# A change to a kernel

A Trainium2 kernel in raw Bass. Each change is traced through the code before it is run; then its result is given, and at the end why.

## The inputs

From the reference program:

~~~python
D_MODEL = 1024
BATCH = 1
SEQ = 512
DEPTH = 1
DEC_BATCH = 8
DEC_SEQ = 1
PAST_LEN = 2048
PAGE_SIZE = 128
EPS = 1e-6
POOL_WINDOWS = (2, 4, 8, 16)
N_POOL_GROUPS = len(POOL_WINDOWS)
D_POOL = D_MODEL
POOL_GROUP = D_POOL // N_POOL_GROUPS
POOL_HIST = max(POOL_WINDOWS) - 1
ATT_GROUPS = ((128, 1), (512, 4), (2048, 16))
N_ATT_GROUPS = len(ATT_GROUPS)
N_SLOTS = 8
HEAD_DIM = 64
N_HEADS = N_ATT_GROUPS * N_SLOTS
D_ATT = N_HEADS * HEAD_DIM
D_ATT_OUT = N_SLOTS * HEAD_DIM
D_FF = 2816
CONV_W = 3
D_IN = D_POOL + 3 * D_ATT + 2 * D_MODEL
IN_SPLITS = (D_POOL, D_POOL + D_ATT, D_POOL + 2 * D_ATT, D_POOL + 3 * D_ATT, D_POOL + 3 * D_ATT + D_MODEL)
kernel_name = 'hybrid_pool_dilated_attn_convffn_step'
_drawn_inputs = setup_inputs
def setup_inputs(seed: int = 0) -> dict:
    key = jax.random.key(seed)
    ks = jax.random.split(key, 28)
    f32 = jnp.float32
    def nrm(k, shape, s=1.0):
        return jax.random.normal(k, shape, f32) * s
    def gain(k):
        return 1.0 + nrm(k, (DEPTH, D_MODEL), 0.05)
    L = [min(win, PAST_LEN) for win, _ in ATT_GROUPS]
    return {
        'x_prompt': nrm(ks[0], (BATCH, SEQ, D_MODEL)),
        'x_sample': nrm(ks[1], (DEC_BATCH, DEC_SEQ, D_MODEL)),
        'c_prompt': nrm(ks[2], (BATCH, D_MODEL)),
        'c_sample': nrm(ks[3], (DEC_BATCH, D_MODEL)),
        'cache_k_w128': nrm(ks[4], (DEPTH, DEC_BATCH, L[0], N_SLOTS, HEAD_DIM)),
        'cache_v_w128': nrm(ks[5], (DEPTH, DEC_BATCH, L[0], N_SLOTS, HEAD_DIM)),
        'cache_k_w512': nrm(ks[6], (DEPTH, DEC_BATCH, L[1], N_SLOTS, HEAD_DIM)),
        'cache_v_w512': nrm(ks[7], (DEPTH, DEC_BATCH, L[1], N_SLOTS, HEAD_DIM)),
        'cache_k_w2048': nrm(ks[8], (DEPTH, DEC_BATCH, L[2], N_SLOTS, HEAD_DIM)),
        'cache_v_w2048': nrm(ks[9], (DEPTH, DEC_BATCH, L[2], N_SLOTS, HEAD_DIM)),
        'state_pool': nrm(ks[10], (DEPTH, DEC_BATCH, POOL_HIST, D_POOL)),
        'state_conv': nrm(ks[11], (DEPTH, DEC_BATCH, CONV_W - 1, 2 * D_FF)),
        'w_ada': nrm(ks[12], (DEPTH, D_MODEL, 6 * D_MODEL), 0.5 * D_MODEL ** -0.5),
        'b_ada': nrm(ks[13], (DEPTH, 6 * D_MODEL), 0.01),
        'g_pre_mix': gain(ks[14]),
        'g_post_mix': gain(ks[15]),
        'g_pre_ffn': gain(ks[16]),
        'g_post_ffn': gain(ks[17]),
        'w_in': nrm(ks[18], (DEPTH, D_MODEL, D_IN), D_MODEL ** -0.5),
        'w_pool_map': nrm(ks[19], (DEPTH, N_POOL_GROUPS, POOL_GROUP, POOL_GROUP), POOL_GROUP ** -0.5),
        'pool_scale': 1.0 + nrm(ks[20], (DEPTH, D_POOL), 0.1),
        'w_proj_pool': nrm(ks[21], (DEPTH, D_POOL, D_MODEL), D_POOL ** -0.5),
        'w_proj_att': nrm(ks[22], (DEPTH, D_ATT_OUT, D_MODEL), D_ATT_OUT ** -0.5),
        'w_out': nrm(ks[23], (DEPTH, D_MODEL, D_MODEL), D_MODEL ** -0.5),
        'w_up': nrm(ks[24], (DEPTH, D_MODEL, 2 * D_FF), D_MODEL ** -0.5),
        'w_conv': nrm(ks[25], (DEPTH, CONV_W, 2 * D_FF), CONV_W ** -0.5),
        'b_conv': nrm(ks[26], (DEPTH, 2 * D_FF), 0.01),
        'w_down': nrm(ks[27], (DEPTH, D_FF, D_MODEL), D_FF ** -0.5),
    }
def setup_inputs(seed=0):
    import zlib
    import numpy as np
    out = dict(_drawn_inputs(seed))
    spreads = {}
    factors = {'b_ada': 3.604, 'g_post_mix': 4.027, 'g_post_ffn': 4.133, 'b_conv': 8.0}
    for name, (base, spread) in spreads.items():
        noise = np.random.default_rng([zlib.crc32(name.encode()), seed]).standard_normal(out[name].shape)
        drawn = base * np.exp(spread * noise) if base else spread * noise
        out[name] = jnp.asarray(drawn.astype(out[name].dtype))
    for name, factor in factors.items():
        out[name] = (out[name] * factor).astype(out[name].dtype)
    return out
~~~

## The kernel

This version passes the check below. Parts that the changes do not touch are left out, as marked.

~~~python
from contextlib import ExitStack
import concourse.bass as bass
from concourse import mybir
F32 = mybir.dt.float32
F32R = mybir.dt.float32r
BF16 = mybir.dt.bfloat16
ALU = mybir.AluOpType
ACT = mybir.ActivationFunctionType
AX_X = mybir.AxisListType.X
P = 128
D = 1024
KT = D // P
TP = 512
NB = 8
TC = TP + NB
HALF = TC // 2
NS, HD = 8, 64
DA = NS * HD
DILS = (1, 4, 16)
NG = len(DILS)
WINS = tuple(P * d for d in DILS)
PAIRS = NS // 2
NR = 4
POOL_HIST = 15
FF = 2816
FT = FF // P
EPS = 1e-6
NEG = -1e30
BIG = 3e38
NADA = 6 * KT
MC = NB + 1
PROMPT = NB
BLK = 8
RAW = 4
UW = BLK * P
TAIL = POOL_HIST + NB
PRW = 32 - NS + NB * 32
CONV_TAIL = 2 + NB
NU = 15
STEPS = 8
TURN = [
# ... lines 42 to 47 left out
ADA = [(2 * j, 8 + 2 * j) for j in range(4)] + [(4 * c, 4 * c + 2) for c in range(4, 12)]
SADA = 8
OADA = SADA + PAIRS
FIRST, MIDDLE = SADA // 2, OADA // 2
LATE = 12 - MIDDLE
UNITS = (
# ... lines 54 to 57 left out
N = {u: n for n, u in enumerate(UNITS)}
MID = [("map", 0), ("map", 1)] + [("pp", q) for q in range(8)] + [("pa", q) for q in range(4)]
SUMS = (
# ... lines 61 to 64 left out
SUM = {s: i for i, s in enumerate(SUMS)}
PLACE = {0: 0, 1: 1, 2: 2}
for n in range(3, len(UNITS)):
    if UNITS[n] == ("up", 0, 1):
        PLACE[n] = 3
# ... lines 70 to 73 left out
LAST = {n: max(m for m in PLACE if m < n and PLACE[m] == PLACE[n]) for n in PLACE if any(PLACE[m] == PLACE[n] for m in PLACE if m < n)}
LAST_ROWS = [(0, slice(0, D // 2)), (0, slice(D // 2, D)), (1, slice(0, D)), (2, slice(0, D)), (3, slice(0, D // 2)), (3, slice(D // 2, D))]
SPLITS = sorted(PLACE)
SPLIT = {n: i for i, n in enumerate(SPLITS)}
def tiles(x):
    return x.rearrange("(k p) n -> p k n", p=P)
def unit_cols(n):
    return 6 * P if UNITS[n][0] == "down" and UNITS[n][2] == 2 else UW
def program(nc, ins, outs):
# ... lines 83 to 85 left out
    scratch = nc.dram_tensor("sample_qkv", (3 * NG, NB, DA), F32, kind="Internal").ap()
    with ExitStack() as ctx:
        def sem(name):
            return ctx.enter_context(nc.semaphore(name))
        def psum(name, shape):
            return ctx.enter_context(nc.psum_tensor(name, shape, F32))
        top = [2048]
        def region(nbytes):
            at = top[0]
            top[0] = at + (nbytes + 31) // 32 * 32
            assert top[0] <= 229344, top[0]
            return at
        def put(name, shape, dt, at):
            return nc.alloc_sbuf_tensor_at(name, [P, *shape], dt, offset=at)
        def new(name, shape, dt=F32):
            n = 2 if dt == BF16 else 4
            for s in shape:
                n *= s
            return put(name, shape, dt, region(n))
        FULL = KT * TC * 4
        r_act = region(2 * FULL)
# ... lines 107 to 114 left out
        w_lo = [new(f"w_lo{i}", [UW], F32R) for i in range(2)]
        r_ff = top[0]
        r_z = region(2 * FULL)
        thp, tha = put("thp", [KT, TC], F32, r_z), put("tha", [KT, TC], F32, r_z + FULL)
# ... lines 119 to 121 left out
        r_u = region(FULL)
        uT = put("uT", [KT, TC], F32, r_u)
        mix_hi, mix_lo = act_hi, act_lo
        mix_rows = put("mix_rows", [4, D], F32, r_u)
        r_att = region(9 * TC * 4)
        qkvT = put("qkvT", [9, TC], F32, r_att)
        r_o = region(2 * PAIRS * TC * 4)
        o_hi, o_lo = put("o_hi", [PAIRS, TC], F32R, r_o), put("o_lo", [PAIRS, TC], F32R, r_o + PAIRS * TC * 4)
        ada_rows = new("ada_rows", [4, P])
        r_ada = region(4 * UW * 4)
        vec_rows = put("vec_rows", [3, P], F32, r_ada)
        hist_rows = put("hist_rows", [D], F32, r_ada + 2048)
        AW = KT * 2 * P * 4
        r_more = top[0]
        vN = new("vN", [NG, 4, P])
        kN = new("kN", [2, 4, P])
        assert r_more + AW <= top[0]
        ada_raw = [put(f"ada_first{i}", [KT // 2, 4 * P], F32, at)
                   for i, at in enumerate((r_act, r_act + AW, r_o, r_o + AW, r_att, r_att + AW, r_more, r_ada + AW))]
        ada_raw += [put(f"ada_mid{i}", [KT // 2, 4 * P], F32, r_ada + AW * i) for i in range(2)]
        ada_raw += [put(f"ada_last{i}", [KT // 2, 4 * P], F32, at + AW * (i % 2)) for i, at in enumerate((r_att, r_att, r_o, r_o, r_z, r_z, r_z + FULL, r_z + FULL))]
        def ada_slot(s):
            return ada_raw[s if s < SADA else 2 if s == SADA else 8 + s % 2 if s < OADA else 10 + (s - OADA) % 8]
        r_s = top[0]
        w_hi.append(put("w_hi2", [UW], F32R, r_more))
        w_lo.append(put("w_lo2", [UW], F32R, r_more + UW * 4))
        w_hi.append(put("w_hi3", [UW], F32R, r_ada + 8192))
        w_lo.append(put("w_lo3", [UW], F32R, r_ada + 8192 + UW * 4))
        S = new("S", [2, 2, 256])
        PT = new("PT", [2, 512])
        oU = new("oU", [2, TP])
        mask = new("mask", [4, P], BF16)
        region(1600)
        x_sq = put("x_sq", [2, D], F32, r_s)
        sq, ssq = put("sq", [2, TC], F32, r_s), put("ssq", [TC], F32, r_s + 2 * TC * 4)
        mixb, un = put("mixb", [2, TC], F32, r_s + 3 * TC * 4), put("un", [4, TP], F32, r_s + 3 * TC * 4)
        x_new_sq = put("x_new_sq", [2, D], F32, r_s)
        r_pw = region(2 * (16 + TP) * 4)
        pw = put("pw", [2, 16 + TP], F32, r_pw)
        mod = new("mod", [NADA, MC])
        siluT = new("siluT", [KT * MC + 32 - MC])
        own_head, own_sample = new("own_head", [NS]), new("own_sample", [NB])
        vec = new("vec", [3 * 88])
        a_m, a_f, gg_m, gg_f = (new(n, [KT, MC]) for n in ("a_m", "a_f", "gg_m", "gg_f"))
        ident, ones = new("ident", [P]), new("ones", [1])
        smpT = new("smpT", [PAIRS, 9, NB])
        u_tail = new("u_tail", [KT, TAIL])
        hist_sum = new("hist_sum", [KT, NB])
        inv_count = new("inv_count", [16])
        eps = new("eps", [1])
        nrm, x_sum, xn_sum = new("nrm", [6, 4 + NB]), new("x_sum", [5]), new("xn_sum", [4])
        mixS, sSq, sSum = new("mixS", [KT, NB]), new("sSq", [KT, NB]), new("sSum", [NB])
        ind4 = new("ind4", [2, 4])
        near = new("near", [TP])
        stat = new("stat", [2, 2, 2, 4])
        picked, stat_t = new("picked", [16, 4]), new("stat_t", [4, 2, 2])
        gap, wgt, share = new("gap", [2, 2, 4]), new("wgt", [2, 2, 4]), new("share", [2, 2, 4])
        total, rtotal = new("total", [2, 4]), new("rtotal", [2, 4])
        small = new("small", [KT, NB])
        seed = new("seed", [14])
        slots = [put(f"cached{i}", [4, DA], F32, at)
                 for i, at in enumerate((r_ada, r_ada + 8192, r_att, r_att + 8192, r_u, r_u + 8192))]
        kS = [slots[i] for i in (0, 1, 2, 3, 0, 1)]
        qB = [put(f"qB{i}", [4, DA], F32, r_more + 8192 * i) for i in range(2)]
# ... lines 186 to 208 left out
        hu_tail = put("hu_tail", [2 * FT, CONV_TAIL], F32, r_pw)
        conv_rows = put("conv_rows", [2 * NB, P], F32, r_ada)
        cst = put("cst", [2, NB * 2 * FT], F32, r_ada + 8192)
        hu_rows = put("hu_rows", [CONV_TAIL, P], F32, r_cv)
        acc = [psum("acc0", [P, 2, 512]), psum("acc1", [P, 2, 512])]
        psS = psum("psS", [P, 1024])
        psT = psum("psT", [P, 1024])
        psA, psM, psE = psS[:, 256:384], psS[:, 768:896], psS[:, 928:992]
        psO = psT[:, 512:768]
        psA_first, psM_first = ([psS[:, at + P * i:at + P * (i + 1)] for i in range(2)] for at in (0, 512))
        psR = acc[0][:, 0, 400:400 + 4 + NB]
        psA_late = [psS[:, 512 * (c % 2):512 * (c % 2) + P] if c < LATE - 1 else psT[:, 512:512 + P] for c in range(LATE)]
        psM_late = [psT[:, P * (c % 2):P * (c % 2 + 1)] for c in range(LATE)]
        def sums_of(c):
            return psA_first[c % 2] if c < FIRST else psA if c < MIDDLE else psA_late[c - MIDDLE]
        def turned_of(c):
            x = psM_first[c % 2] if c < FIRST else psM if c < MIDDLE else psM_late[c - MIDDLE]
            return x.rearrange("p (a b c) -> p a b c", a=2, b=2)[:, :, :, 0:MC]
        def four_tiles(x, c):
            lo, hi = ADA[c]
            return x[:, lo:lo + 2 * (hi - lo)].rearrange("p (a b) -> p a b", a=2)[:, :, 0:2]
        accv = [a[:, :, 0:HALF] for a in acc]
        psX, psN = psT[:, 512:1024], [psS[:, 512:1024], psT[:, 0:512]]
        rs_p, rs_s1 = psT[:, 0:TP], psT[:, TP:TP + NB]
        rs_s = nrm[:, 5, 4:].unsqueeze(1).to_broadcast([P, KT, NB])
        def halves(x):
            return x.rearrange("p (a b) -> p a b", a=2)
        def by_class(x):
            return x.rearrange("p (r a i) -> p a i r", r=NR, a=2)
        def in_time(x):
            return x.rearrange("p a (i r) -> p a i r", r=NR)
        def blk(x, i):
            return x[:, i * P:(i + 1) * P]
        def cls(x, r):
            return x[:, r * (TC // NR):r * (TC // NR) + P]
# ... lines 244 to 287 left out
        hu_turned, hu_rowed, y_turned, ys_turned, y_ready, ys_ready, y_out = (
            sem(x) for x in ("hu_turned", "hu_rowed", "y_turned", "ys_turned", "y_ready", "ys_ready", "y_out"))
        silu_zeroed, copy_done, rows_done = sem("silu_zeroed"), sem("copy_done"), sem("rows_done")
        block = ctx.enter_context(nc.Block())
        def done(eng, u):
            eng.wait_ge(unit_done, N[u] + 1)
        def evacuated(eng, s):
            eng.wait_ge(acc_free[SUM[s] % 2], SUM[s] // 2 + 1)
        @block.sync
        def _(sp):
            def unit(u, src):
                n = N[u]
                if n >= RAW and n - RAW in SPLIT:
                    sp.wait_ge(lo_ready, SPLIT[n - RAW] + 1)
                elif n >= RAW:
                    sp.wait_ge(unit_done, n - RAW + 1)
                sp.dma_start(raw[:, n % RAW, 0:unit_cols(n)].rearrange("p (k n) -> p k n", n=src.shape[-1]), src).then_inc(raw_full[n % RAW], 16)
            def block_of(w, at, cols=P):
                return tiles(w)[:, :, at:at + cols]
            def ada_load(s):
# ... lines 308 to 333 left out
            def shifted(g, kv):
                j, n = ((4, 1016), (16, 1022), (89, 736))[g]
                a = caches[g][kv][0].rearrange("b l s d -> b (l s d)")[:, DA:]
                o = outs["new"][g][kv][1][0].rearrange("b l s d -> b (l s d)")[:, 0:(WINS[g] - 1) * DA]
                return tuple(x.rearrange("b (e j n) -> b e j n", e=16, n=n) for x in (o, a)), j
            def copy(g, j):
                for kv in range(2):
                    (o, a), _ = shifted(g, kv)
                    sp.dma_start(o[:, :, j:j + 1, :], a[:, :, j:j + 1, :]).then_inc(copy_done, 16)
            def rows_of(p, g, kv):
                o = outs["new"][g][kv][0][0, 0].rearrange("t s d -> t (s d)")[:, (p + PAIRS) * P - DA:(p + PAIRS + 1) * P - DA]
                return o.rearrange("(i r) c -> i r c", r=NR) if g else o
            def store_v(p, g):
                sp.wait_ge(v_nat, p * NG + g + 1)
                sp.dma_start(rows_of(p, g, 1), vN[:, g, :, :] if g else vN[:, 0, 3, :]).then_inc(v_out[g], 16)
            def store_k(p, g):
                i = p * NG + g
                sp.wait_ge(k_nat, i + 1)
                sp.dma_start(rows_of(p, g, 0), kN[:, i % 2, :, :] if g else kN[:, i % 2, 0, :]).then_inc(k_out[i % 2], 16)
# ... lines 353 to 357 left out
            rows = lambda x: x.rearrange("a (m c) -> (a m) c", c=P)
            sp.dma_start(vec_rows[0:48, 0, :], rows(ins["b_ada"])).then_inc(vec_loaded, 16)
            for i, n in enumerate(("g_pre_mix", "g_post_mix", "g_pre_ffn", "g_post_ffn", "pool_scale")):
                sp.dma_start(vec_rows[48 + 8 * i:56 + 8 * i, 0, :], rows(ins[n])).then_inc(vec_loaded, 16)
            wc = rows(ins["w_conv"][0])
            sp.dma_start(vec_rows[0:88, 1, :], wc[0:88, :]).then_inc(vec_loaded, 16)
            sp.dma_start(vec_rows[0:44, 2, :], wc[88:132, :]).then_inc(vec_loaded, 16)
            sp.dma_start(vec_rows[44:88, 2, :], rows(ins["b_conv"])).then_inc(vec_loaded, 16)
            def pair_unit(n):
                _, p, k = UNITS[n]
                if k < 9:
                    g, part = divmod(k, 3)
                    at = p * P + (D + part * NG * DA + g * DA)
                elif k < 11:
                    at = p * 2 * P + (k - 9) * P
                else:
                    at = p * 2 * P + (D + 3 * NG * DA + (k - 11) // 2 * D + (k - 11) % 2 * P)
                unit(UNITS[n], block_of(w_in, at))
# ... lines 376 to 382 left out
            def cached(i, kv):
                g, h = divmod(i, 2)
                return caches[g][kv][0, 4 * h:4 * h + 4].rearrange("b (i e) s d -> i b e (s d)", e=DILS[g])[:, :, 0, :]
            def load_k(i):
                if i < 2:
                    sp.wait_ge(ada_done, OADA - 1 + i)
                if i == 2:
                    done(sp, ("map", 0, 0))
                if i >= 4:
                    sp.wait_ge(score_sum, i - 3)
                sp.dma_start(kS[i][:, :, :], cached(i, 0)).then_inc(kS_full[i % 4], 16)
            def load_v(i):
                if i < 2:
                    sp.wait_ge(prod_done, i + 3)
                else:
                    sp.wait_ge(score_sum, i + 1)
                sp.dma_start(vS[i][:, :, :], cached(i, 1)).then_inc(vS_full, 16)
# ... lines 400 to 436 left out
            def proj_pool(i):
                unit(("pp", i, 0), block_of(ins["w_proj_pool"][0], i * P))
            def proj_att(i):
                unit(("pa", i, 0), tiles(ins["w_proj_att"][0])[:, :, i * 2 * P:(i + 1) * 2 * P])
# ... lines 441 to 529 left out
            sp.dma_start(outs["y"][1].rearrange("b t n -> (b t) n"), ys_rows[0:NB, :]).then_inc(y_out, 16)
            sp.wait_ge(y_out, 16 * (len(LAST_ROWS) + 1))
            sp.wait_ge(rows_done, 16 * (2 + CONV_TAIL))
            sp.wait_ge(new_rows, 16 * 2 * NG)
# ... lines 534 to 542 left out
            def step(ins_):
                n[0] += 1
                ins_.then_inc(pool_step, 1)
                pool.wait_ge(pool_step, n[0])
# ... lines 547 to 607 left out
        def _(act):
            def split(n):
                if n not in SPLIT:
                    return
                act.wait_ge(raw_full[n % RAW], 16 * (n // RAW + 1))
                if n in LAST:
                    act.wait_ge(unit_done, LAST[n] + 1)
                if n == 2:
                    act.wait_ge(ada_done, SADA - 1)
                act.activation(w_hi[PLACE[n]][:, 0:unit_cols(n)], raw[:, n % RAW, 0:unit_cols(n)], ACT.Copy).then_inc(hi_ready, 1)
            def free(s):
                return acc_free[SUM[s] % 2]
            def of(s):
                return accv[SUM[s] % 2]
# ... lines 622 to 630 left out
            act.wait_ge(xs_turned, 1)
            act.activation(xsT[:, :, :], acc[0][:, 1, 256:256 + KT * NB].rearrange("p (a b) -> p a b", a=KT), ACT.Copy).then_inc(xs_out, 1)
            act.wait_ge(vec_turned, 1)
            act.activation(vec[:, :], acc[1][:, 1, 0:3 * 88], ACT.Copy).then_inc(vec_out, 1)
            def root(n):
                c = slice(0, 5 if n == 1 else 4 + NB)
                act.wait_ge(mean_ready, n)
                act.activation(nrm[:, 1, c], nrm[:, 0, c], ACT.Sqrt).then_inc(std_ready, 1)
# ... lines 639 to 651 left out
            def turned_weights(p, j):
                t = p * STEPS + j
                act.wait_ge(turned, t + 1)
                if t >= 2:
                    act.wait_ge(valued, t // 2)
                src, dst = (x.rearrange("p (h c n) -> p h c n", h=2, c=2)[:, :, 1 if j == 0 else 0:2, :] for x in (psT[:, 0:512], PT[:, t % 2, :]))
                act.activation(dst, src, ACT.Copy).then_inc(copied, 1)
            def exps(p, i):
                for j in (2 * i, 2 * i + 1):
                    t, lo = p * STEPS + j, P if j == 0 else 0
                    for h in range(2):
                        act.wait_ge(maxed, 2 * t + h + 1)
                        act.activation(S[:, t % 2, h, lo:], S[:, t % 2, h, lo:], ACT.Exp, bias=stat[:, j // 4, 0, h, j % 4:j % 4 + 1], scale=-1.0,
                                       accum_out=stat[:, j // 4, 1, h, j % 4:j % 4 + 1]).then_inc(expd, 1)
            def weights(p):
                act.wait_ge(gap_ready, p + 1)
                act.activation(wgt[:, :, :, :], gap[:, :, :, :], ACT.Exp).then_inc(wgt_ready, 1)
            def joined(p):
                act.wait_ge(o_joined, p + 1)
                act.activation(o_hi[:, p, 0:TP], oU[:, 0, :], ACT.Copy).then_inc(o_hid, 1)
# ... lines 672 to 730 left out
                def merged_hi(i):
                    act.wait_ge(merged, i + 1)
                    act.activation(act_hi[:, i, :], tha[:, i, :], ACT.Copy).then_inc(act_ready, 1)
# ... lines 734 to 749 left out
            def late_evac(c):
                act.wait_ge(ada_done, OADA + 2 * c + 2)
                act.wait_ge(folded, MIDDLE + c - 1)
                act.activation(ada_rows[:, c % 4, :], sums_of(MIDDLE + c), ACT.Copy).then_inc(ada_rowed, 1)
            def taken(s, m, n, gg, b, scale):
                if m >= 2:
                    act.wait_ge(ssqd, 7 * (n // 8) + m - 1)
                act.activation(halves(sq[:, m % 2, :]), of(s), ACT.Square, scale=scale).then_inc(squared, 1)
                if m >= 2:
                    act.wait_ge(mix_turned, n - 1)
                act.activation(halves(b[:, m % 2, :]), of(s), ACT.Identity, scale=gg[:, m, PROMPT:MC]).then_inc(mix_out, 1)
            def last_rows(n, dst):
                act.wait_ge(mix_turned, n)
                act.activation(dst[:, :, 7 * P:], psX.rearrange("p (a b) -> p a b", a=4), ACT.Copy).then_inc(rows_out, 1)
# ... lines 764 to 855 left out
        def _(dve):
            n = [0]
            def mark(ins_):
                n[0] += 1
                ins_.then_inc(dve_step, 1)
                return n[0]
            def mine():
                dve.wait_ge(dve_step, n[0])
            def split(n):
                if n not in SPLIT:
                    return
                dve.wait_ge(hi_ready, SPLIT[n] + 1)
                cols = unit_cols(n)
                if n in LAST:
                    dve.wait_ge(unit_done, LAST[n] + 1)
                dve.tensor_tensor(w_lo[PLACE[n]][:, 0:cols], raw[:, n % RAW, 0:cols], w_hi[PLACE[n]][:, 0:cols].bitcast(F32), ALU.subtract).then_inc(lo_ready, 1)
            def free(s):
                return acc_free[SUM[s] % 2]
            def of(s):
                return accv[SUM[s] % 2]
            def ada_evac(c):
                dve.wait_ge(ada_done, 2 * c + 2)
                if c >= 2:
                    dve.wait_ge(folded, c - 1)
                dve.tensor_copy(ada_rows[:, c % 4, :], sums_of(c)).then_inc(ada_rowed, 1)
            def modulation(c):
                dve.wait_ge(folded, c + 1)
                lo, hi = ADA[c]
                dst = mod[:, lo:lo + 2 * (hi - lo), :].rearrange("p (a b) m -> p a b m", a=2)[:, :, 0:2, :]
                dve.tensor_tensor(dst, turned_of(c), four_tiles(vec, c).unsqueeze(3).to_broadcast([P, 2, 2, MC]), ALU.add).then_inc(ada_out, 1)
            def gains(dst, k0, nk, scale0, g0, plus):
                v = vec[:, g0 + k0:g0 + k0 + nk].unsqueeze(2).to_broadcast([P, nk, MC])
                return dve.scalar_tensor_tensor(dst[:, k0:k0 + nk, :], mod[:, scale0 + k0:scale0 + k0 + nk, :], plus, v, ALU.add, ALU.mult)
            dve.memset(siluT[:, KT * MC:], 0.0).then_inc(silu_zeroed, 1)
            dve.wait_ge(c_tanhed, 1)
            dve.scalar_tensor_tensor(c_silu[0:MC, :], c_tanh[0:MC, :], 1.0, c_rows[0:MC, :], ALU.add, ALU.mult).then_inc(c_ready, 1)
            dve.wait_ge(pool_k, 1)
            bs, b2 = slice(0, NB * NS), slice(NB * NS, P)
            for r in (bs, b2):
                dve.tensor_reduce(own_head[r, :], ident[r, r].rearrange("p (b h) -> p h b", h=NS), AX_X, ALU.add)
                ins_ = dve.tensor_reduce(own_sample[r, :], ident[r, r].rearrange("p (b h) -> p b h", h=NS), AX_X, ALU.add)
            ins_.then_inc(masks_ready, 1)
            mark(dve.tensor_reduce(ind4[:, 0, :], ident[:, :].rearrange("p (a b) -> p b a", b=4), AX_X, ALU.add))
            mine()
            mark(dve.tensor_scalar(ind4[:, 1, :], ind4[:, 0, :], -NEG, NEG, ALU.mult, ALU.add))
            mine()
            mark(dve.tensor_copy(near[:, :].rearrange("p (i r) -> p i r", r=NR), ident[:, :].unsqueeze(2).to_broadcast([P, P, NR])))
            dve.wait_ge(pool_k, 2)
            m3 = mask[:, 3, :].rearrange("p (a b) -> p a b", b=4)
            mark(dve.tensor_tensor(m3, m3, ind4[:, 1, :].unsqueeze(1).to_broadcast([P, 32, 4]), ALU.add))
            mark(dve.memset(x_sum[:, :], 1.0))
            mine()
            for t in range(4):
                dve.wait_ge(x_loaded[t], 16)
                if t >= 2:
                    dve.wait_ge(x_summed, t - 1)
                dve.tensor_tensor_reduce(x_sq[:, t % 2, :], x_rows[:, t, :], x_rows[:, t, :], 1.0, 0.0, ALU.mult, ALU.add,
                                         x_sum[:, t:t + 1]).then_inc(x_summed, 1)
            dve.wait_ge(xs_loaded, 16)
            dve.wait_ge(x_summed, 3)
            dve.tensor_tensor_reduce(x_sq[0:NB, 0, :], xs_rows[0:NB, :], xs_rows[0:NB, :], 1.0, 0.0, ALU.mult, ALU.add, x_sum[0:NB, 4:5]).then_inc(x_summed, 1)
            def inverse_root(n):
                c = slice(0, 5 if n == 1 else 4 + NB)
                v, r0, h, r1 = nrm[:, 0, c], nrm[:, 2, c], nrm[:, 3, c], nrm[:, 5, c]
# ... lines 920 to 941 left out
            def lo_of(u, k, base):
                dve.wait_ge(act_ready, base + k + 1)
                mine()
                dve.tensor_tensor(act_lo[:, k, 0:TP], u, act_hi[:, k, 0:TP].bitcast(F32), ALU.subtract).then_inc(act_split, 1)
            def normed(k):
                dve.tensor_tensor(uT[:, k, 0:TP], xT[:, k, :], rs_p, ALU.mult).then_inc(xr_ready, 1)
            def modulated(k):
                dve.wait_ge(xr_ready, k + 1)
                mark(dve.tensor_scalar(xT[:, k, :], uT[:, k, 0:TP], a_m[:, k, PROMPT:MC], mod[:, k, PROMPT:MC], ALU.mult, ALU.add))
# ... lines 951 to 983 left out
            def sum_hist():
                dve.wait_ge(hist_turned, 1)
                for gi in range(4):
                    win = 2 ** (gi + 1)
                    at = gi // 2 * 512 + gi % 2 * 240
                    src = psT[:, at:at + 240].rearrange("p (k b t) -> p k b t", k=2, b=NB)[:, :, :, 16 - win:]
                    ins_ = dve.tensor_reduce(hist_sum[:, 2 * gi:2 * gi + 2, :], src, AX_X, ALU.add)
                ins_.then_inc(hist_ready, 1)
            def scored_steps(p, i):
                dve.wait_ge(scored, p * STEPS // 2 + i + 1)
                if p or i:
                    dve.wait_ge(turned, p * STEPS + 2 * i)
                dve.memset(seed[:, 11:12], 0.0)
                for j in (2 * i, 2 * i + 1):
                    t, lo = p * STEPS + j, P if j == 0 else 0
                    m = mask[:, 2 * (j // 4):2 * (j // 4) + 2, :].rearrange("p a b -> p (a b)")
                    for h in range(2):
                        at = 512 * h + 256 * (j % 2)
                        dve.tensor_tensor_reduce(S[:, t % 2, h, lo:], psS[:, at + lo:at + 256], m[:, lo:], -1.0, BIG, ALU.add, ALU.min,
                                                 stat[:, j // 4, 0, h, j % 4:j % 4 + 1]).then_inc(maxed, 1)
            def take_values(p, i):
                dve.wait_ge(valued, p * STEPS // 2 + i + 1)
                dve.tensor_copy(oU[:, i // 2, 2 * P * (i % 2):2 * P * (i % 2) + 2 * P], psO).then_inc(o_taken, 1)
# ... lines 1007 to 1027 left out
            def join(p):
                in_order = lambda x: x.rearrange("p (r i) -> p i r", r=NR)
                timed = lambda x: x.rearrange("p (i r) -> p i r", r=NR)
                dve.wait_ge(share_spread, p + 1)
                dve.wait_ge(o_taken, (p + 1) * STEPS // 2)
                mark(dve.tensor_tensor(oU[:, 0, :], oU[:, 0, :], psT[:, 0:TP], ALU.mult))
                mark(dve.tensor_tensor(in_order(oU[:, 1, :]), in_order(oU[:, 1, :]), timed(psT[:, TP:2 * TP]), ALU.mult))
                mine()
                dve.tensor_tensor(timed(oU[:, 0, :]), timed(oU[:, 0, :]), in_order(oU[:, 1, :]), ALU.add).then_inc(o_joined, 1)
                dve.wait_ge(o_hid, p + 1)
                dve.tensor_tensor(o_lo[:, p, 0:TP], oU[:, 0, :], o_hi[:, p, 0:TP].bitcast(F32), ALU.subtract).then_inc(o_lod, 1)
# ... lines 1039 to 1080 left out
            def sample_scores(i):
                g, h = divmod(i, 2)
                dve.wait_ge(prod_done, i + 1)
                if i == 0:
                    dve.wait_ge(o_lod, PAIRS)
                src = kS[i][:, :, :].rearrange("p b (s d) -> p b s d", d=HD)
                dve.tensor_reduce(sall[:, g, 4 * h:4 * h + 4, :], src, AX_X, ALU.add).then_inc(score_sum, 1)
# ... lines 1088 to 1112 left out
            def merge_lo(i):
                dve.wait_ge(act_ready, 8 + i + 1)
                dve.tensor_tensor(act_lo[:, i, :], tha[:, i, :], act_hi[:, i, :].bitcast(F32), ALU.subtract).then_inc(merged_split, 1)
# ... lines 1116 to 1177 left out
            def sample_conv():
                dve.wait_ge(conv_turned, 1)
                for j in range(2):
                    src = psS[:, 512 * j:512 * j + NB * 2 * FT].rearrange("p (b m) -> p b m", b=NB)
                    w = vec[:, 88 + 44 * j:132 + 44 * j].unsqueeze(1).to_broadcast([P, NB, 2 * FT])
                    dve.tensor_tensor(cst[:, j, :].rearrange("p (b m) -> p b m", b=NB), src, w, ALU.mult).then_inc(conv_used, 1)
                dve.wait_ge(conv_used, 2)
                dve.tensor_tensor(hsc[:, :, :].rearrange("p b m -> p (b m)"), cst[:, 0, :], cst[:, 1, :], ALU.add).then_inc(hsc_ready, 1)
            def add_square(n, base, m):
                if m == 7:
                    return
                dve.wait_ge(squared, n + 1)
                if m:
                    dve.wait_ge(ssqd, base + m)
                dve.tensor_tensor(ssq[:, :], ssq[:, :], sq[:, m % 2, :], ALU.add).then_inc(ssqd, 1)
            def take_samples(s, n, gg):
                m = n % 8
                dve.wait_ge(mix_out, n + 1)
                dve.tensor_tensor(mixS[:, m, :], of(s)[:, 1, HALF - NB:], gg[:, m, 0:NB], ALU.mult).then_inc(free(s), 1)
            def rows(n, dst):
                m = n % 8
                dve.wait_ge(mix_turned, n + 1)
                dve.tensor_copy(dst[:, :, m * P:(m + 1) * P], psX.rearrange("p (a b) -> p a b", a=4)).then_inc(rows_out, 1)
            def update_samples():
                mark(dve.tensor_tensor(small[:, :, :], mixS[:, :, :], rs_s, ALU.mult))
                mine()
                return dve.tensor_tensor(xsT[:, :, :], xsT[:, :, :], small[:, :, :], ALU.add)
# ... lines 1205 to 1236 left out
            def scaled(t, k0, nk):
                c = slice(k0 * P, (k0 + nk) * P)
                dve.tensor_scalar(mix_rows[:, t, c], x_rows[:, t, c], nrm[:, 5, t:t + 1], None, ALU.mult).then_inc(xn_dve, 1)
# ... lines 1240 to 1252 left out
            def normed_odd(k):
                dve.wait_ge(xn_turned, k + 1)
                if k >= 4:
                    dve.wait_ge(act_split, 8 + k - 3)
                dve.tensor_scalar(un[:, k % 4, :], psN[1], a_f[:, k, PROMPT:MC], mod[:, 24 + k, PROMPT:MC], ALU.mult, ALU.add).then_inc(u_ready, 1)
# ... lines 1258 to 1302 left out
            for m in range(8):
                for part in range(3):
                    split(N["down", m, part] + 2)
                    if m and part == 0:
                        rows(8 + m - 1, ffn_rows)
                add_square(8 + m, 7, m)
                take_samples(("down", m), 8 + m, gg_f)
# ... lines 1310 to 1317 left out
        def _(pe):
            def blocks(s, slot, pairs, hi, lo, first=True, last=True):
                b = SUM[s] % 2
                for i, (blk_, t) in enumerate(pairs):
                    wh, wl = blk(w_hi[slot], blk_), blk(w_lo[slot], blk_)
                    for j, (w, x) in enumerate(((wh, hi), (wh, lo), (wl, hi))):
                        for half in range(2):
                            ins_ = pe.matmul(acc[b][:, half, 0:HALF], w, x[:, t, half * HALF:(half + 1) * HALF],
                                             start=first and i == 0 and j == 0, stop=last and i == len(pairs) - 1 and j == 2)
                return ins_
            def one_half(s, slot, pairs, hi, lo, half):
                c = slice(half * HALF, (half + 1) * HALF)
                for i, (blk_, t) in enumerate(pairs):
                    wh, wl = blk(w_hi[slot], blk_), blk(w_lo[slot], blk_)
                    for j, (w, x) in enumerate(((wh, hi), (wh, lo), (wl, hi))):
                        ins_ = pe.matmul(acc[SUM[s] % 2][:, half, 0:HALF], w, x[:, t, c], start=i == 0 and j == 0, stop=i == len(pairs) - 1 and j == 2)
                return ins_
            def ready(u):
                pe.wait_ge(lo_ready, SPLIT[N[u]] + 1)
                return PLACE[N[u]]
            def take(s):
                if SUM[s] >= 2:
                    pe.wait_ge(acc_free[SUM[s] % 2], SUM[s] // 2)
            put_in = {"scores": 0, "adas": 0, "folds": 0, "stats": 0}
            def first_bank_read():
                if put_in["scores"]:
                    pe.wait_ge(maxed, put_in["scores"])
                if put_in["adas"]:
                    pe.wait_ge(ada_rowed, put_in["adas"])
            def second_bank_read():
                if put_in["scores"]:
                    pe.wait_ge(maxed, put_in["scores"])
                if put_in["folds"]:
                    pe.wait_ge(ada_out, put_in["folds"])
                if put_in["stats"]:
                    pe.wait_ge(gap_ready, put_in["stats"])
            def ada(s):
                c = s // 2
                pe.wait_ge(ada_in[s % 8], 16 * (s // 8 + 2))
                if s % 2 == 0 and FIRST <= c < MIDDLE:
                    first_bank_read()
                if s % 2 == 0 and 2 <= c < FIRST:
                    pe.wait_ge(ada_rowed, c - 1)
                for i in range(KT // 2):
                    k = s % 2 * 4 + i
                    for j in range(4):
                        ins_ = pe.matmul(sums_of(c)[32 * j:32 * j + 32, :], siluT[:, MC * k:MC * k + 32], ada_slot(s)[:, i, j * P:(j + 1) * P],
                                         start=k == 0, stop=k == KT - 1)
                ins_.then_inc(ada_done, 1)
                put_in["adas"] = c + 1
            def fold(c):
                pe.wait_ge(ada_rowed, c + 1)
                if c >= FIRST:
                    second_bank_read()
                elif c >= 2:
                    pe.wait_ge(ada_out, c - 1)
                pe.transpose(psM_first[c % 2] if c < FIRST else psM, ada_rows[:, c % 4, :], ident[:, :]).then_inc(folded, 1)
                put_in["folds"] = c + 1
            pe.wait_ge(pool_k, 1)
            pe.wait_ge(c_ready, 1)
            for k in range(KT):
                ins_ = pe.transpose(acc[1][:, 0, k * MC:(k + 1) * MC], c_silu[0:MC, k * P:(k + 1) * P], ident[0:MC, 0:MC])
            ins_.then_inc(silu_turned, 1)
            def sums(x, first, last):
                for j in range(4):
                    pe.matmul(psR[:, j:j + 1], blk(x, j), ones[:, :], start=first and j == 0, stop=False)
                return pe.matmul(psR[:, 4:], ones[:, :].to_broadcast([P, P]), x[:, TP:TC], start=False, stop=last)
            def turn(n, b):
                pe.wait_ge(mix_out, n + 1)
                if n:
                    pe.wait_ge(rows_out, n)
                for t in range(4):
                    ins_ = pe.transpose(blk(psX, t), blk(b[:, n % 2, :], t), ident[:, :])
                ins_.then_inc(mix_turned, 1)
            def hi_pass(units, slots_, t, first, base, hidden):
                pe.wait_ge(act_ready, base + t + 1)
                pe.wait_ge(us_hid, hidden)
                for s, slot in zip(units, slots_):
                    for i, w in enumerate((w_hi, w_lo)):
                        for half in range(2):
                            pe.matmul(acc[SUM[s] % 2][:, half, 0:HALF], blk(w[slot], t), act_hi[:, t, half * HALF:(half + 1) * HALF],
                                      start=first and i == 0, stop=False)
            def lo_pass(units, slots_, t, last, base):
                pe.wait_ge(act_split, base + t + 1)
                for s, slot in zip(units, slots_):
                    for half in range(2):
                        ins_ = pe.matmul(acc[SUM[s] % 2][:, half, 0:HALF], blk(w_hi[slot], t), act_lo[:, t, half * HALF:(half + 1) * HALF],
                                         start=False, stop=last)
                    if last:
                        ins_.then_inc(unit_done, 1)
            def busy(n):
                for _ in range(n):
                    pe.transpose(acc[1][:, 0, 0:P], ident[:, :], ident[:, :])
            def spread():
                pe.wait_ge(rooted, 1)
                for j in range(5):
                    ins_ = pe.transpose(psT[:, j * P:(j + 1) * P], nrm[:, 5, j:j + 1].to_broadcast([P, P]), ident[:, :])
                ins_.then_inc(rs_ready, 1)
            for i in range(8):
                t, k0 = i // 2, i % 2 * 4
                if i % 2 == 0:
                    pe.wait_ge(x_loaded[t], 16)
                if i >= 2:
                    pe.wait_ge(x_out, i - 1)
                for k in range(4):
                    at = 512 * (i % 2) + k * P
                    ins_ = pe.transpose(psT[:, at:at + P], x_rows[:, t, (k0 + k) * P:(k0 + k + 1) * P], ident[:, :])
                ins_.then_inc(x_turned, 1)
            pe.wait_ge(xs_loaded, 16)
            for k in range(KT):
                ins_ = pe.transpose(acc[0][:, 1, 256 + k * NB:256 + (k + 1) * NB], xs_rows[0:NB, k * P:(k + 1) * P], ident[0:NB, 0:NB])
            ins_.then_inc(xs_turned, 1)
            pe.wait_ge(vec_loaded, 16 * 9)
            for i in range(3):
                ins_ = pe.transpose(acc[1][:, 1, 88 * i:88 * i + 88], vec_rows[0:88, i, :], ident[0:88, 0:88])
            ins_.then_inc(vec_turned, 1)
            pe.wait_ge(silu_out, 1)
            pe.wait_ge(silu_zeroed, 1)
            busy(13)
            ada(0)
            busy(14)
            ada(1)
            pe.wait_ge(x_out, 8)
            spread()
            fold(0)
            busy(30)
            ada(2)
            busy(18)
            ada(3)
            def first_units(t):
                if t == 0:
                    pe.wait_ge(xs_out, 1)
                    pe.wait_ge(vec_out, 1)
                two, slots_ = [("pair", 0, k) for k in range(2)], [ready(("pair", 0, k)) for k in range(2)]
                hi_pass(two, slots_, t, t == 0, 0, t // 2 + 1)
                lo_pass(two, slots_, t, t == KT - 1, 0)
            for j in range(1, 4):
                first_units(2 * j - 2)
                fold(j)
                first_units(2 * j - 1)
                if j < 3:
                    ada(2 * j + 2)
                    ada(2 * j + 3)
            first_units(6)
            first_units(7)
            def turn_hist():
                pe.wait_ge(hist_loaded, 16)
                for k in range(KT):
                    at = (k % 4) * NB * POOL_HIST + 512 * (k // 4)
                    ins_ = pe.transpose(psT[:, at:at + NB * POOL_HIST], hist_rows[0:NB * POOL_HIST, k * P:(k + 1) * P],
                                        ident[0:NB * POOL_HIST, 0:NB * POOL_HIST])
                ins_.then_inc(hist_turned, 1)
            def scores(p, i):
                if i == 0:
                    evacuated(pe, ("pair", p, 0))
                    evacuated(pe, ("pair", p, 1))
                if i == 2:
                    evacuated(pe, ("pair", p, 6))
# ... lines 1476 to 1478 left out
                for j in (2 * i, 2 * i + 1):
                    for c in range(1 if j < 4 else 2):
                        for h in range(2):
                            rows = slice(64 * h, 64 * h + 64)
                            at = 512 * h + 256 * (j % 2)
                            if j == 0:
                                ins_ = pe.matmul(psS[:, at + P:at + 2 * P], blk(qkvT[rows, 0, :], 0), blk(qkvT[rows, 1, :], 0), start=True, stop=True)
                            elif j < 4:
                                ins_ = pe.matmul(psS[:, at:at + 2 * P], blk(qkvT[rows, 0, :], j), qkvT[rows, 1, (j - 1) * P:(j + 1) * P], start=True, stop=True)
                            else:
                                ins_ = pe.matmul(psS[:, at + c * P:at + (c + 1) * P], cls(qkvT[rows, 3 + 3 * c, :], j - 4), cls(qkvT[rows, 4 + 3 * c, :], j - 4),
                                                 start=True, stop=True)
                put_in["scores"] = 2 * (p * STEPS + 2 * i + 2)
                ins_.then_inc(scored, 1)
            def values(p, i):
                pe.wait_ge(copied, p * STEPS + 2 * i + 2)
                pe.wait_ge(v_nat, p * NG + (1, 2, 3, 3)[i])
                pe.wait_ge(k_nat, p * NG + (1, 1, 1, 3)[i])
                if p or i:
                    pe.wait_ge(o_taken, p * STEPS // 2 + i)
                for j in (2 * i, 2 * i + 1):
# ... lines 1500 to 1506 left out
            def turn_weights(p, j):
                t = p * STEPS + j
                pe.wait_ge(expd, 2 * t + 2)
                if t:
                    pe.wait_ge(copied, t)
                if j == 0 and p:
                    pe.wait_ge(o_lod, p)
                for h in range(2):
                    for c in range(1 if j == 0 else 0, 2):
                        ins_ = pe.transpose(blk(psT[:, 0:512], 2 * h + c), blk(S[:, t % 2, h, :], c), ident[:, :])
                ins_.then_inc(turned, 1)
            def turn_kv(p, k, which, done_):
                pe.wait_ge(hist_ready, 1)
                if p:
                    pe.wait_ge(o_lod, p)
                for r in range(4):
                    src = cls(qkvT[:, which, :], r) if k else blk(qkvT[:, which, :], r)
                    if k == 0 and which == 1:
                        if r:
                            continue
                        src = blk(qkvT[:, which, :], 3)
                    ins_ = pe.transpose(psT[:, 512 + r * P:512 + (r + 1) * P], src, ident[:, :])
                ins_.then_inc(done_, 1)
            def move_stat(p):
                pe.wait_ge(expd, 2 * STEPS * (p + 1))
                second_bank_read()
                put_in["stats"] = p + 1
                for b in range(4):
                    ins_ = pe.matmul(psE[:, 16 * b:16 * b + 16], blk(near[:, :], b), stat[:, 1, :, :, :].rearrange("p s h r -> p (s h r)"), start=True, stop=True)
                ins_.then_inc(stat_moved, 1)
            def spread_shares(p):
# ... lines 1538 to 1542 left out
                for g in range(2):
                    for b in range(4):
                        for h in range(2):
                            at = 512 * g + b * P
                            ins_ = pe.matmul(psT[64 * h:64 * h + 64, at:at + P], share[:, g, h, b:b + 1].to_broadcast([P, 64]), ident[:, :],
                                             start=True, stop=True)
                ins_.then_inc(share_spread, 1)
            for p in range(PAIRS):
                for what, k in TURN:
                    s = ("pair", p, k)
                    if what == "unit":
                        if p or k >= 2:
                            slot = ready(s)
                            take(s)
# ... lines 1557 to 1559 left out
                    elif what == "v":
                        evacuated(pe, ("pair", p, 3 * k + 2))
                        if p or k:
                            pe.wait_ge(v_nat, p * NG + k)
                            pe.wait_ge(k_nat, p * NG + (1 if k else 0))
                            pe.wait_ge(o_taken, p * STEPS // 2 + k)
                        turn_kv(p, k, 3 * k + 2, v_turned)
                    elif what == "k":
                        evacuated(pe, ("pair", p, 3 * k + 1))
                        pe.wait_ge(v_nat, p * NG + (3 if k else 1))
                        if p or k:
                            pe.wait_ge(k_nat, p * NG + k)
                            pe.wait_ge(o_taken, p * STEPS // 2 + (3 if k else 0))
# ... lines 1573 to 1601 left out
            def sample_in():
                pe.wait_ge(score_sum, 6)
                pe.wait_ge(tail_ready, 1)
                for g in range(NG):
                    ins_ = pe.transpose(psT[0:NB * NS, 512 + g * P:512 + (g + 1) * P], sall[:, g, :, :].rearrange("p a b -> p (a b)"), ident[:, :])
                ins_.then_inc(smp_in, 1)
            def sample_turn():
                pe.wait_ge(o_new_ready, 1)
                for g in range(NG):
                    ins_ = pe.transpose(psT[:, g * NB * NS:(g + 1) * NB * NS], sc[0:NB * NS, g * P:(g + 1) * P], ident[0:NB * NS, 0:NB * NS])
                ins_.then_inc(smp_turned, 1)
            def sample_values():
                pe.wait_ge(pr_ready, 1)
                pe.wait_ge(vS_full, 96)
                for g in range(NG):
                    for j in range(4):
                        for h in range(2):
                            rows = slice(64 * (j % 2) + 32 * h, 64 * (j % 2) + 32 * h + 32)
                            at = 32 - NS + 32 * (4 * h + j) - NS * j
                            ins_ = pe.matmul(psT[rows, 512:1024], prT[:, g, at:at + 32], vS[2 * g + h][:, j, :],
                                             start=g == 0 and j < 2, stop=g == NG - 1 and j >= 2)
                ins_.then_inc(pv_done, 1)
            def sample_out():
                pe.wait_ge(masks_ready, 1)
                pe.wait_ge(o_rowed, 1)
                for p in range(PAIRS):
                    ins_ = pe.matmul(psT[:, p * NB:(p + 1) * NB], o_rows[:, 2 * p:2 * p + 2, :].rearrange("p a b -> p (a b)"),
                                     own_sample[:, :], start=True, stop=True)
                ins_.then_inc(smp_summed, 1)
            for pos, (what, m) in enumerate(MID):
# ... lines 1632 to 1644 left out
                if what == "pp":
# ... lines 1646 to 1651 left out
                    if m == 7:
                        sample_turn()
                    blocks(("pp", m), slot, [(i, i) for i in range(KT // 2, KT)], mix_hi, mix_lo, first=False).then_inc(unit_done, 1)
                    if m == 1:
                        pe.wait_ge(o_lod, PAIRS)
# ... lines 1657 to 1687 left out
            def late_ada(s):
                c = (s - OADA) // 2
                if s % 2 == 0 and c == 0:
                    pe.wait_ge(conv_used, 2)
                if s % 2 == 0 and 2 <= c < LATE - 1:
                    pe.wait_ge(ada_rowed, MIDDLE + c - 1)
                if s % 2 == 0 and c == LATE - 1:
                    pe.wait_ge(rows_out, 8)
                ada(s)
            def late_couple(c):
                late_ada(OADA + 2 * c)
                late_ada(OADA + 2 * c + 1)
            def late_fold(c):
                pe.wait_ge(ada_rowed, MIDDLE + c + 1)
                if c:
                    pe.wait_ge(ada_out, MIDDLE + c)
                pe.transpose(psM_late[c], ada_rows[:, c % 4, :], ident[:, :]).then_inc(folded, 1)
            for m in range(2, 8):
                slot = ready(("out", m, 0))
# ... lines 1707 to 1712 left out
                if m == 7:
                    late_fold(1)
                blocks(("out", m), slot, [(6, 6), (7, 7)], act_hi, act_lo, first=False).then_inc(unit_done, 1)
                if m == 3:
                    pe.wait_ge(conv_loaded, 16)
# ... lines 1718 to 1730 left out
            pe.wait_ge(squared, 8)
            sums(sq[:, 1, :], False, True).then_inc(summed, 1)
            turn(7, mixb)
            late_couple(2)
# ... lines 1735 to 1738 left out
            pe.wait_ge(xs_new_summed, 1)
            pe.matmul(psR[:, 4:], ones[:, :].to_broadcast([P, P]), sSum[:, :], start=True, stop=True).then_inc(summed, 1)
            late_ada(OADA + 9)
            late_fold(3)
# ... lines 1743 to 1808 left out
            pe.wait_ge(squared, 16)
            sums(sq[:, 1, :], False, True).then_inc(summed, 1)
            turn(15, ffnb)
            pe.wait_ge(hu_rowed, 2)
# ... lines 1813 to 1816 left out
def kernel(**inputs):
# ... lines 1818 to 1822 left out
    for name, a in inputs.items():
        a = np.ascontiguousarray(a)
        arrays[f"in_{name}"] = a
        ins[name] = nc.dram_tensor(f"in_{name}", a.shape, mybir.dt.from_np(a.dtype), kind="ExternalInput").ap()
    names = []
    def out(name, *shape):
        names.append(f"out_{name}")
        return nc.dram_tensor(f"out_{name}", shape, F32, kind="ExternalOutput").ap()
# ... lines 1831 to 1839 left out
~~~

## The check

Each version is built for the chip and then run in the instruction-level simulator with its race detector on. The run must end, and the outputs must be finite and agree with the reference within bounds. A version can fail by a data race, a semaphore race, a deadlock, NaN or inf, wrong values, a read of memory that it has not written, or a refusal by the build. The simulator fills memory that was never written with NaN and refuses most reads of bytes that still belong to an earlier tile.

## Change 1, to the kernel above

~~~diff
--- before.py
+++ after.py
@@ -149,6 +149,8 @@
         w_lo.append(put("w_lo3", [UW], F32R, r_ada + 8192 + UW * 4))
         S = new("S", [2, 2, 256])
         PT = new("PT", [2, 512])
+        warm = put("warm", [2, 512], F32R, top[0])
+        warm_half = put("warm_half", [2, 512], BF16, r_ada + 6144)
         oU = new("oU", [2, TP])
         mask = new("mask", [4, P], BF16)
         region(1600)
@@ -886,6 +888,8 @@
             def gains(dst, k0, nk, scale0, g0, plus):
                 v = vec[:, g0 + k0:g0 + k0 + nk].unsqueeze(2).to_broadcast([P, nk, MC])
                 return dve.scalar_tensor_tensor(dst[:, k0:k0 + nk, :], mod[:, scale0 + k0:scale0 + k0 + nk, :], plus, v, ALU.add, ALU.mult)
+            dve.memset(warm[:, :, :].bitcast(F32), 0.0).then_inc(silu_zeroed, 1)
+            dve.memset(warm_half[:, :, :], 0.0).then_inc(silu_zeroed, 1)
             dve.memset(siluT[:, KT * MC:], 0.0).then_inc(silu_zeroed, 1)
             dve.wait_ge(c_tanhed, 1)
             dve.scalar_tensor_tensor(c_silu[0:MC, :], c_tanh[0:MC, :], 1.0, c_rows[0:MC, :], ALU.add, ALU.mult).then_inc(c_ready, 1)
@@ -1405,9 +1409,11 @@
                                          start=False, stop=last)
                     if last:
                         ins_.then_inc(unit_done, 1)
-            def busy(n):
-                for _ in range(n):
-                    pe.transpose(acc[1][:, 0, 0:P], ident[:, :], ident[:, :])
+            def busy(moving, n, rows=P, cols=P, start=True):
+                for i in range(n):
+                    out = acc[1][0:cols, 0, 0:moving.shape[-1]] if len(moving.shape) == 2 else acc[1][0:cols, 0, 0:2 * moving.shape[-1]].rearrange("p (a b) -> p a b", a=2)
+                    w = warm_half if moving.dtype == BF16 else warm
+                    pe.matmul(out, w[0:rows, 0, P * (i % 2):P * (i % 2) + cols], moving, start=start or i == 0, stop=start or i == n - 1)
             def spread():
                 pe.wait_ge(rooted, 1)
                 for j in range(5):
@@ -1432,17 +1438,24 @@
                 ins_ = pe.transpose(acc[1][:, 1, 88 * i:88 * i + 88], vec_rows[0:88, i, :], ident[0:88, 0:88])
             ins_.then_inc(vec_turned, 1)
             pe.wait_ge(silu_out, 1)
-            pe.wait_ge(silu_zeroed, 1)
-            busy(13)
+            pe.wait_ge(silu_zeroed, 3)
+            busy(warm_half[:, 1, 0:260], 6)
+            busy(warm[:, 1, 0:260], 6)
             ada(0)
-            busy(14)
+            busy(warm[:, 1, 0:512].rearrange("p (a b) -> p a b", b=2)[:, :, 0], 6)
+            busy(warm[:, 1, 1:261], 6)
             ada(1)
             pe.wait_ge(x_out, 8)
             spread()
             fold(0)
-            busy(30)
+            busy(warm[0:64, 1, 0:260], 7, rows=64)
+            busy(warm[:, 1, 0:260], 7, cols=64)
+            busy(warm[:, 1, 0:260], 8, start=False)
+            busy(warm_half[:, 1, 0:512], 5)
             ada(2)
-            busy(18)
+            busy(warm[:, 1, 0:320], 6)
+            busy(warm[0:32, 1, 0:512], 4, rows=32)
+            busy(warm[:, :, 0:130], 6)
             ada(3)
             def first_units(t):
                 if t == 0:
~~~

### Trace

1. The diff, in order.
 - Allocation: `warm`, [2,512] F32R, 4096 bytes at `top[0]` after `PT`; `warm_half`, [2,512] BF16, 2048 bytes at `r_ada + 6144`. Neither calls `region`.
 - DVE: two memsets ahead of the `siluT` memset, each adding 1 to `silu_zeroed`.
 - PE: `busy` becomes a matmul loop into `acc[1][0:cols, 0, ...]`, with weights from half 0 of `warm` or `warm_half`.
 - PE calls: `silu_zeroed` wait raised from 1 to 3; eleven `busy` calls replace four, with N of 256, 260, 320, 512 and 2x130, K of 128, 64 and 32, M of 128 and 64.

2. Where does `warm` lie? `S` takes 2*2*256*4 = 4096 bytes at `r_s` and `PT` takes 4096 more, so `warm` covers `r_s+8192..r_s+12288`. `oU` is [2,512] F32, the same 4096 bytes. `x_sq` is 2*1024*4 = 8192 bytes from `r_s` and stops exactly where `warm` starts. The square sums issued by DVE between `busy` calls therefore miss it. `mask` follows `oU`, so the gpsimd mask work is also outside.

3. Can a later owner of those bytes write before PE has finished reading? The printed `oU` writers start with `take_values`, which waits `valued`, a PE result issued long after `ada(3)`. The Trainium skill's TensorE page says that matmuls start and complete in program order, so a later PE increment covers all the warm reads. `mixb` (`r_s+6240` to `r_s+10400`) and `un` overlap `warm` too. `taken` writes `mixb` only after `("out", m)` sums, and `un` waits `xn_turned`; both come after the warm phase.

4. Where does `warm_half` lie? `vec_rows` is 3*128*4 = 1536 bytes at `r_ada`. `hist_rows` is 4096 bytes at `r_ada+2048`, ending at 6144. The first-phase ada buffer in this region is at `r_ada + AW`, AW = 8*2*128*4 = 8192. The new bytes 6144..8192 fall in the gap between printed tenants. `region(4 * UW * 4)` is 16384 bytes, so they are in bounds.

5. Does an ada load overwrite `warm_half` too early? `ada_slot(8)` is buffer 2 at `r_o`, `ada_slot(9)` is `ada_raw[9]` at `r_ada+8192`, and `ada_slot(10)` is `ada_raw[8]` at `r_ada`, the first to cover it. That load writes 0..8192 and so replaces `hist_rows` as well; `turn_hist` reads those and is defined after `first_units(7)`, past every `busy` call. `ada_load` is partly left out, so its wait is not shown. Any wait protecting the history read follows the warm reads on the same in-order PE. Cached slot 0 waits `ada_done` at 11, while the last warm read lies between `ada(2)` and `ada(3)`. The homes of `c_rows`, `c_tanh` and `c_silu` are on lines left out and cannot be tested against these bytes.

6. Are all warm bytes written before they are read? `warm[:, :, :].bitcast(F32)` clears all 1024 words in each of 128 partitions, and `warm_half[:, :, :]` clears all 1024 halves. The largest reads are `warm[0:32, 1, 0:512]`, `warm_half[:, 1, 0:512]` and weights at 128:256. The off-by-one call reads 1:261, inside 512. `warm[:, 1, 0:512]` split with b=2 and indexed 0 gives 256 elements of step 2, last index 510. All lie inside.

7. Does the wait count hold? DVE adds 1+1+1 = 3 and PE waits `>= 3`, so all three must have completed. Neither new memset waits for anything, so no cycle arises with `c_tanhed` or `c_ready`. The printed lines show no other waiter on `silu_zeroed`. A total of 3 with a wait of 3 cannot be met by a subset.

8. What did the bank hold? `busy` now reaches up to 512 columns of `acc[1]` half 0, where 128 were used before. The silu transposes put KT*MC = 72 columns there. ACT's reading of them is finished at `pe.wait_ge(silu_out, 1)`, just ahead of the first call. The vector turn goes to `acc[1][:, 1, ...]`, the next bank, so its possible later ACT read does not share the bank. The xs turn and `psR` are in `acc[0]`. Columns 0:512 FP32 fill 2048 bytes, exactly one bank as the skill's PSUM page allows.

9. Trips of the loop. Default `start=True` gives start and stop on every trip. With `start=False`, n=8: i=0 has start True and stop False; i=3 has both False; i=7 has stop True. All eight name partitions 0..127 and columns 0..259, so the group opens and closes on the same area. The weight halves alternate 0:128 and 128:256. For rows=64, w is [64,128] against [64,260]. For cols=64, w is [128,64] and out is [64,260]. For rows=32, K is 32 on both sides. The 3-D call has moving [128,2,130] and out columns 0:260 viewed as 2x130.

10. Can the garbage reach a result? The products are all zero. `first_units(0)` uses `("pair",0,1)` in `acc[1]`, and `hi_pass` has `start=first and i == 0` true at t=0, so each half's bits are cleared and overwritten. The narrower 64-partition outputs leave nothing that this start misses, because it writes all 128 partitions. `psS` and `psT`, which hold the ada sums and the spread, are not touched.

11. Are the operands legal? BF16 against BF16 into FP32 PSUM is ordinary. Both operands are F32R in the other calls, as in `blocks`, but some forms are new, among them a step of 2 in the moving operand, a start one word in, and M = 64. The start at word 1 is 4-byte aligned, which meets the skill's SBUF rule of element-size alignment. Contiguity is described there as speed. The Trainium skill does not say whether F32R restricts step, parity or columns; every count here (256, 260, 320, 512, 130) is even. All start partitions are 0, so tile positions agree. The F32R bytes come from a memset viewed as F32, and no printed rule covers a builder check on that. This risk remains open.

12. Do the removed transposes carry anything? They had no increment, and `ident` readiness still comes from `pe.wait_ge(pool_k, 1)`. The order of `ada(0..3)`, `spread` and `fold(0)` is kept, as is the `x_out` wait.

13. Weighing. No fault follows from the printed lines. The riskiest aliased access is `warm` over `oU`, closed by `dve.wait_ge(valued, ...)` in `take_values`. What could still break it is a refusal of an unusual F32R operand, or an early tenant of the two borrowed areas on unprinted lines. A pass is the forecast.

Verdict before the run: it passes the check (chance of passing: 66 in 100).

### Result

The version passed the check. It also gave the right result on a Trainium2 chip.

## Why change 1 passed

A near version read memory that it had not written, or went out of bounds:

~~~text
RuntimeError: Attempt to read data for sbuf tensor warm_half_103 (id: 60) accessed memory that's potentially conflicting with
  - warm_102 (line 99, 
~~~

From that version to this one:

~~~diff
--- before.py
+++ after.py
@@ -151,5 +151,5 @@
         PT = new("PT", [2, 512])
         warm = put("warm", [2, 512], F32R, top[0])
-        warm_half = put("warm_half", [2, 1024], BF16, top[0])
+        warm_half = put("warm_half", [2, 512], BF16, r_ada + 6144)
         oU = new("oU", [2, TP])
         mask = new("mask", [4, P], BF16)
@@ -890,4 +890,5 @@
                 return dve.scalar_tensor_tensor(dst[:, k0:k0 + nk, :], mod[:, scale0 + k0:scale0 + k0 + nk, :], plus, v, ALU.add, ALU.mult)
             dve.memset(warm[:, :, :].bitcast(F32), 0.0).then_inc(silu_zeroed, 1)
+            dve.memset(warm_half[:, :, :], 0.0).then_inc(silu_zeroed, 1)
             dve.memset(siluT[:, KT * MC:], 0.0).then_inc(silu_zeroed, 1)
             dve.wait_ge(c_tanhed, 1)
@@ -1411,5 +1412,5 @@
             def busy(moving, n, rows=P, cols=P, start=True):
                 for i in range(n):
-                    out = acc[1][0:cols, 0, 0:moving.shape[-1]] if len(moving.shape) == 2 else acc[1][0:cols, :, 0:moving.shape[-1]]
+                    out = acc[1][0:cols, 0, 0:moving.shape[-1]] if len(moving.shape) == 2 else acc[1][0:cols, 0, 0:2 * moving.shape[-1]].rearrange("p (a b) -> p a b", a=2)
                     w = warm_half if moving.dtype == BF16 else warm
                     pe.matmul(out, w[0:rows, 0, P * (i % 2):P * (i % 2) + cols], moving, start=start or i == 0, stop=start or i == n - 1)
@@ -1438,5 +1439,5 @@
             ins_.then_inc(vec_turned, 1)
             pe.wait_ge(silu_out, 1)
-            pe.wait_ge(silu_zeroed, 2)
+            pe.wait_ge(silu_zeroed, 3)
             busy(warm_half[:, 1, 0:260], 6)
             busy(warm[:, 1, 0:260], 6)
~~~

The weak point is who owns the bytes that `warm_half` reads. Here `warm_half` is `[2, 512]` BF16 at `r_ada + 6144`, 2048 bytes ending at `r_ada + 8192`. `hist_rows` ends where it begins, and the first-phase ada tile at `r_ada + AW` starts where it ends. `dve.memset(warm_half[:, :, :], 0.0)` writes it under its own name, and `pe.wait_ge(silu_zeroed, 3)` waits for all three DVE memsets before the first `busy`.

The near version put `warm_half`, `[2, 1024]` BF16, at `top[0]`. That is 4096 bytes, exactly those of `warm`. Only `warm` was cleared, and the first call was `busy(warm_half[:, 1, 0:260], 6)`. The message names this: a read of `warm_half_103` conflicts with `warm_102`. The deciding rule comes from the message: in most reads, bytes last written under one tensor's name may not be read under another's, even when they hold zeros.

The near version also sent the 3-D call's output to `acc[1][0:cols, :, ...]`, across two banks. The PSUM page limits a trn2 matmul to one bank. Its message does not concern this (not run separately), and the new view stays in half 0, columns 0:260.

The trace in hindsight. Steps 4, 6 and 7 decided it: `warm_half` has 2048 bytes in the gap 6144..8192, is cleared in full under its own name, and is covered by the wait for 3. Steps 8 and 9 keep every output in one bank. Step 5 rested on the partly unprinted `ada_load` and on the unseen homes of `c_rows`, `c_tanh` and `c_silu`. Step 10 assumed that `("pair", 0, 1)` uses `acc[1]`, although `SUMS` is left out. The pass settles step 11's doubt that the build might refuse F32R with a step of 2, a start one word in, or M = 64. The chip run gave right results with them too.

To carry over. When a scratch tensor is laid over borrowed SBUF bytes, check that those bytes are written under that same tensor's name before its first read, and that the reader's wait count includes that write. For most reads, zeros written through an overlapping tensor do not satisfy the checker.
